# A change to a kernel

A Trainium2 kernel in raw Bass. Each change is traced through the code before it is run; then its result is given, and at the end why.

## The inputs

From the reference program:

~~~python
D_MODEL = 1024
BATCH = 1
SEQ = 512
DEPTH = 1
ROPE_THETA = 10000.0
NORM_EPS = 1e-6
Q_BLOCK = 128
DIFF_HEADS = 4
DIFF_HEAD_DIM = 64
DIFF_V_DIM = 2 * DIFF_HEAD_DIM
DIFF_WIDTH = DIFF_HEADS * DIFF_V_DIM
DIFF_QK_COLS = DIFF_HEADS * 2 * DIFF_HEAD_DIM
MLA_HEADS = 4
MLA_NOPE = 128
MLA_ROPE = 64
MLA_V = 128
MLA_Q_RANK = 384
MLA_KV_RANK = 256
MLA_WIDTH = MLA_HEADS * MLA_V
SPLIT_SIZES = (DIFF_QK_COLS, DIFF_QK_COLS, DIFF_WIDTH, DIFF_WIDTH,
               MLA_Q_RANK, MLA_KV_RANK, MLA_ROPE, MLA_WIDTH,
               D_MODEL, D_MODEL)
IN_COLS = sum(SPLIT_SIZES)
GRID_W = 64
CTX_LEN = 256
N_MIXERS = 2
N_HY_LAYERS = (DEPTH + N_MIXERS - 1) // N_MIXERS
N_ML_LAYERS = DEPTH // N_MIXERS
EPS = 1e-6
SHORT_W = 3
HY_EMB_BANDS = 16
HY_EMB_DIM = 1 + 2 * HY_EMB_BANDS
HY_FILTER_WIDTH = 64
HY_MAX_DECAY = math.log(1e-2) / 0.3
HY_MIN_DECAY = math.log(1e-2) / 1.5
ML_INNER = 2 * D_MODEL
ML_HEADS = 4
ML_HEAD_DIM = ML_INNER // ML_HEADS
ML_QKV_BLOCK = 4
def setup_inputs(seed=0):
    out = dict(first_inputs(seed))
    for name, value in second_inputs(seed + 1).items():
        if name != "x":
            out[name + "_2"] = value
    return out
def setup_inputs(seed=0):
    import zlib
    import numpy as np
    out = dict(_drawn_inputs(seed))
    spreads = {}
    factors = {'diff_lambda_q1': 8.0,
     'diff_lambda_k1': 5.835,
     'diff_lambda_q2': 200.0,
     'diff_lambda_k2': 2.683,
     'diff_subln': 4.235,
     'mla_q_norm': 8.0,
     'mla_kv_norm': 8.0,
     'mod_b_2': 3.383,
     'norm_g_2': 8.0,
     'final_g_2': 19.799,
     'hy_b_in_2': 8.0,
     'hy_sc_b_2': 8.0,
     'hy_f_b1_2': 8.0,
     'hy_f_b2_2': 7.698,
     'hy_f_b3_2': 7.082,
     'hy_freq_2': 8.0,
     'hy_b_out_2': 200.0,
     'ffn_conv_b_2': 59.027}
    for name, (base, spread) in spreads.items():
        noise = np.random.default_rng([zlib.crc32(name.encode()), seed]).standard_normal(out[name].shape)
        drawn = base * np.exp(spread * noise) if base else spread * noise
        out[name] = jnp.asarray(drawn.astype(out[name].dtype))
    for name, factor in factors.items():
        out[name] = (out[name] * factor).astype(out[name].dtype)
    return out
~~~

## The kernel

This version passes the check below. Parts that the changes do not touch are left out, as marked.

~~~python
from contextlib import ExitStack
import math
import numpy as np
import concourse.bass as bass
from concourse import mybir
F32 = mybir.dt.float32
BF16 = mybir.dt.bfloat16
F32R = mybir.dt.float32r
I32 = mybir.dt.int32
ALU = mybir.AluOpType
ACT = mybir.ActivationFunctionType
AX = mybir.AxisListType
P = 128
SEQ, D = 512, 1024
TT = SEQ // P
KD = D // P
NORM_EPS = 1e-6
HEADS = 4
HALF = 32
UNITS = 2 * HEADS
Q_RANK, KV_RANK = 384, 256
KQ, KKV = Q_RANK // P, KV_RANK // P
# ... lines 23 to 27 left out
ROWS, COLS = SEQ // 64, 64
# ... lines 29 to 33 left out
NF = SEQ // RES
# ... lines 35 to 41 left out
RING = 3
MASKED = 1e30
MOD_POOL_COLS = 128
MOD_POOL = 4 * D // MOD_POOL_COLS
MOD_DVE_COLS = 256
# ... lines 47 to 52 stand in the diff
PI_1 = 6.28125
PI_2 = float(np.float32(np.round((TWO_PI - PI_1) * 2 ** 20) / 2 ** 20))
PI_3 = float(np.float32(TWO_PI - PI_1 - PI_2))
ROUNDER = 1.5 * 2.0 ** 23
PI_BELOW = float(np.nextafter(np.float32(math.pi), np.float32(0)))
SMALL = {}
_at = 0
for _name, _n in (("ident", P), ("norm_in", KD), ("norm_g1", KD), ("norm_g2", KD), ("q_norm", KQ), ("kv_norm", KKV),
                  ("hy_b_in", 24), ("hy_sc_w", 72), ("hy_sc_b", 24), ("conv_w", 9 * KF), ("conv_b", KF),
                  ("cond", KD), ("mod_b", 4 * KD), ("minus_t", TT), ("f_b", 3), ("freq", 1), ("subln", 1)):
    SMALL[_name] = slice(_at, _at + _n)
# ... lines 64 to 67 left out
for _name, _n in (("pos_emb", SEQ), ("f_w1", FW), ("f_w2", FW), ("f_w3", 2 * FW)):
    EARLY[_name] = slice(_at, _at + _n)
# ... lines 70 to 73 left out
for _name, _n in (("inv_freq", HALF), ("lam", 4 * 64)):
    ROWED[_name] = slice(_at, _at + _n)
# ... lines 76 to 88 left out
NET_AFTER = (2, 4, 7)
PIECES = 4
def slot_of(c):
    return RING - 1 if c == C_FOUT else (c if c < C_FOUT else c - 1) % (RING - 1)
def build_program(nc, x_d, pos_d, stream_d, mod_d, mod_b_d, small_d, early_d, rowed_d, masks_d,
# ... lines 94 to 96 left out
    def sem(name):
        if name not in sems:
            sems[name] = ctx.enter_context(nc.semaphore(name))
        return sems[name]
    with ctx:
# ... lines 102 to 104 left out
        def sb_twice(name, shape, places=None):
# ... lines 106 to 108 left out
            if places is None:
# ... lines 110 to 114 left out
        def part(ap):
# ... lines 116 to 120 left out
        hT = sb_twice("hT", [P, KD, SEQ])
# ... lines 122 to 133 left out
        bank = [ctx.enter_context(nc.psum_tensor(f"bank{i}", [P, 512], F32))[:, :] for i in range(8)]
        def at(kb, n, tiles=None):
            ap = arena[:, int(kb * 256):int(kb * 256) + n]
            return ap if tiles is None else ap.rearrange("p (a b) -> p a b", a=tiles)
# ... lines 138 to 141 left out
        qT = at(0, 2048, HEADS)
        kT = at(8, 2048, HEADS)
        dv = at(16, 2048, TT)
        qn = at(24, 2048, HEADS)
        kn = at(32, 2048, HEADS)
        mv = at(40, 2048, TT)
        qrT = at(48, 1024, 2)
        krT = at(52, 512)
        early = at(54, N_EARLY)
# ... lines 151 to 157 stand in the diff
        qr = at(85, 1024, TT)
        dgate = at(75, 2048, TT)
        mgate = at(83, 2048, TT)
        modw_dve = [at(65, 2048, KD), at(75, 2048, KD)]
# ... lines 162 to 171 left out
        sgd = at(91, KD * SEQ, KD)
        sgm = at(32, KD * SEQ, KD)
# ... lines 174 to 182 left out
        norm_half = [at(79, 512)[0:1, :], row[0:1, SEQ:D]]
# ... lines 184 to 189 left out
        h3T = row[:, 0:SEQ]
        rope_tmp = row[:, SEQ:D]
# ... lines 192 to 199 left out
        x0c = at(0, KD * SEQ, KD)
# ... lines 201 to 206 left out
        def y_high(k):
            return zT[:, k, 512:1024] if k < 4 else hT[:, k, :]
        def hyz_bank(i):
            return 4 + i if i < PIECES else 4 + (i - PIECES) % 3
# ... lines 211 to 214 left out
        hid = at(0, KF * SEQ, KF)
        conv = [at(50 + 2 * i, 512) for i in range(2)]
        x_low = x_sb[:].rearrange("p a (b c) -> p (a b) c", c=SEQ)
        hT_low = at(54, KD * SEQ, KD)
        out_tok = [at(54 + 4 * i, D) for i in range(TT)]
        x4_squares = at(44, 512)
        hid_highs = at(70, 20 * SEQ, 20)
        def hid_high(k):
            return at(70 + 2 * k, 512) if k < 20 else hT[:, k - 20, :]
# ... lines 224 to 238 left out
        FIRST_UKV = len(pieces)
        pieces += [(C_UKV, j, "latk_done", 4 * (j + 1)) for j in range(2)]
        FIRST_MGATE = len(pieces)
        pieces += [(C_MGATE, j, "fill_done", 4) for j in range(4)]
        FIRST_GATE = len(pieces)
        pieces += [(C_GD0, j, "fill_done", j + 5) for j in range(4)]
        pieces += [((C_GD1, C_GM0, C_GM1)[j // 4], j % 4, "gate_done", j + 1) for j in range(12)]
        FIRST_PD = len(pieces)
        pieces += [(C_PD + j // 4, j % 4, "merge_done", 2 * (j + 1)) for j in range(8)]
        FIRST_WO = len(pieces)
# ... lines 249 to 256 left out
        FIRST_UP = len(pieces)
# ... lines 258 to 271 left out
        def piece_parts(p):
            c, j = pieces[p][0:2]
            high = ring[:, RING - 1, (p % PIECES) * PIECE:(p % PIECES + 1) * PIECE]
            if c in BY_TOKENS or c >= C_DOWN:
                n = 2 * (LAT_W if c in (C_LAT0, C_LAT1) else 512)
                return chunk(c)[:, j * n:(j + 1) * n], high[:, 0:n]
            if c == C_UQ:
                return chunk(c)[:, j * UQ_W:(j + 1) * UQ_W], high[:, 0:UQ_W]
            if c == C_UKV:
                return (chunk(c)[:, 0:KKV * UKV_W].rearrange("p (k f) -> p k f", k=KKV)[:, :, j * 512:(j + 1) * 512],
                        high.rearrange("p (k f) -> p k f", k=KKV))
            if c in (C_PD, C_PM):
                return (chunk(c).rearrange("p (k f) -> p k f", k=HEADS)[:, :, j * 2 * P:(j + 1) * 2 * P],
                        high.rearrange("p (k f) -> p k f", k=HEADS))
            return (chunk(c).rearrange("p (k f) -> p k f", k=KD)[:, :, j * P:(j + 1) * P],
                    high.rearrange("p (k f) -> p k f", k=KD))
# ... lines 288 to 297 left out
        NORM_BANK = (2, 3)
        N2_BANKS = (1, 2)
        N3_BANKS = (4, 5, 6, 7)
        def exps_before(u):
# ... lines 302 to 307 stand in the diff
        def squares_at(name, i):
            if name in ("x1", "x2"):
                return 13 + 2 * i + (name == "x2")
            return {"n1": 1, "lat": 5, "x3_left": 21, "x3": 25, "x4_left": 29, "x4": 33}[name] + i
        def mod_sum(j):
            return mod_back[:, j * P:(j + 1) * P]
        cq_low = chunk(C_UQ)[:, KQ * UQ_W:KQ * UQ_W + KQ * SEQ].rearrange("p (k t) -> p k t", k=KQ)
# ... lines 315 to 322 left out
        def _(sp):
            for m in range(TT):
                sp.dma_start(x_sb[:, m, :], x_d[m * P:(m + 1) * P, :]).then_inc(sem(f"x_in{m}"), 16)
            def load_chunk(c):
# ... lines 327 to 330 left out
                n = {C_UQ: KQ * UQ_W, C_UKV: KKV * UKV_W}.get(c, SLOT)
                sp.dma_start(chunk(c)[:, 0:n], stream_d[c][:, 0:n]).then_inc(sem(f"chunk_landed{slot_of(c)}"), 16)
            for p in range(PIECES):
                sp.dma_start(piece_parts(p)[0], stream_d[C_DQ][:, p * PIECE:(p + 1) * PIECE]).then_inc(sem(f"first_landed{p}"), 16)
# ... lines 335 to 359 left out
        def _(pe):
            held = {}
            def take(b, name, count):
                if b in held and held[b] != (name, count):
                    pe.wait_ge(sem(held[b][0]), held[b][1])
                held[b] = (name, count)
            def product(out, pairs):
                for n, (l, r) in enumerate(pairs):
                    ins = nc.tensor.matmul(out, l, r, start=n == 0, stop=n == len(pairs) - 1)
                return ins
            def product3(out, lefts, rights, start=True, stop=True, terms=((0, 0), (0, 1), (1, 0))):
                passes = [(part(l[i]), part(r[j])) for i, j in terms
                          for l, r in zip(lefts, rights)]
                for n, (l, r) in enumerate(passes):
                    ins = nc.tensor.matmul(out, l, r, start=start and n == 0, stop=stop and n == len(passes) - 1)
                return ins
# ... lines 376 to 379 left out
            def first_tiles(p, low_input, b0, name, tag, readers, turned, between=None, tile_end=None):
                turned(0)
                turned(1)
                for k in range(KD):
                    pe.wait_ge(sem(f"{tag}_high"), k + 1)
                    for i in range(PIECES):
                        low, high = piece_parts(p + i)
                        if k == 0:
                            pe.wait_ge(sem("piece_high"), p + i + 1)
# ... lines 389 to 394 left out
                for i in range(PIECES):
                    low, high = piece_parts(p + i)
                    pe.wait_ge(sem("piece_low"), p + i + 1)
# ... lines 398 to 405 left out
            def split_tile(p, low_input, b, name, out, count):
                pe.wait_ge(sem("piece_low"), p + 1)
                take(b, out, count)
                low, high = piece_parts(p)
                product3(bank[b], [(high[:, k, :], low[:, k, :]) for k in range(KD)],
                         [(hT[:, k, :], low_input[:, k, :]) for k in range(KD)]).then_inc(sem(name), 1)
# ... lines 412 to 424 left out
            def first_chunk():
                for k in range(KD):
                    pe.wait_ge(sem("n1_high"), k + 1)
                    if k % 2 == 0:
                        pe.wait_ge(sem("piece_high"), k // 2 + 1)
# ... lines 430 to 437 left out
                for q in range(PIECES):
                    pe.wait_ge(sem("piece_low"), q + 1)
                    pe.wait_ge(sem("input_split"), low_at("n1", 2 * q + 1))
                    low, high = piece_parts(q)
                    for m in range(TT):
                        tokens = slice(m * P, (m + 1) * P)
                        product3(bank[4 + m], [(hT[:, 2 * q + i, tokens], x_low[:, 2 * q + i, tokens]) for i in range(2)],
                                 [(high[:, i * 512:(i + 1) * 512], low[:, i * 512:(i + 1) * 512]) for i in range(2)],
                                 start=False, stop=q == PIECES - 1, terms=((0, 1), (1, 0))).then_inc(sem("in_done"), 1)
            def project_tokens(p, n_pieces, width, b0, name, held_by, inputs, high_part, low_part, by_tile=0,
                               between=None):
                def piece_product(q, m):
                    low, high = piece_parts(p + q)
                    tokens = slice(m * P, (m + 1) * P)
# ... lines 452 to 455 left out
                for q in range(n_pieces - by_tile):
                    pe.wait_ge(sem("piece_low"), p + q + 1)
                    inputs(q)
                    for m in range(TT):
                        if q == 0:
                            take(b0 + m, *held_by(m))
                        piece_product(q, m)
                    if q == 0 and between:
                        between()
                if by_tile:
                    pe.wait_ge(sem("piece_low"), p + n_pieces)
# ... lines 467 to 470 left out
            def hT_high(k):
                return hT[:, k, :]
            def x_low_k(k):
                return x_low[:, k, :]
# ... lines 475 to 482 left out
            def turn_roped(t):
                pe.wait_ge(sem("rope_out"), 4 * t + 4)
                for h in range(HEADS):
                    i = 4 * t + h
                    take(i % 4, "qk_out", i + 1)
# ... lines 488 to 494 left out
            take(0, "lat_out", 1)
            turn(0, [kr2[:, m, :] for m in range(TT)]).then_inc(sem("lat_turned"), 1)
            pe.wait_ge(sem("lat_scaled"), 2)
            for i in range(KQ + KKV):
                take((i + 1) % 4, "lat_low", i + 1)
                turn((i + 1) % 4, [lat[:, m, i * P:(i + 1) * P] for m in range(TT)]).then_inc(sem("lat_turned"), 1)
            def two_parts(piece, k, s):
                low, high = piece
                return (high[:, k, s], low[:, k, s]) if k is not None else (high[:, s], low[:, s])
            pe.wait_ge(sem("lat_low"), KQ)
            pe.wait_ge(sem("piece_low"), FIRST_UQ + KQ)
            uq = [piece_parts(FIRST_UQ + k) for k in range(KQ)]
            for m in range(TT):
                tokens = slice(m * P, (m + 1) * P)
                take(4 + m, "qr_out", m + 1)
                product3(bank[4 + m][:, 0:256], [(cqT[:, k, tokens], cq_low[:, k, tokens]) for k in range(KQ)],
                         [two_parts(w, None, slice(512, 768)) for w in uq]).then_inc(sem("latq_done"), 1)
            for h in range(HEADS):
                take(4 + h, "qn_out", h + 1)
                product3(bank[4 + h], [two_parts(w, None, slice(h * P, (h + 1) * P)) for w in uq],
                         [(cqT[:, k, :], cq_low[:, k, :]) for k in range(KQ)]).then_inc(sem("latq_done"), 1)
            pe.wait_ge(sem("lat_low"), KQ + KKV)
            pe.wait_ge(sem("piece_low"), FIRST_UKV + 1)
            ukv = [piece_parts(FIRST_UKV + j) for j in range(2)]
            for h in range(HEADS):
                take(4 + h, "latk_out", h + 1)
                product3(bank[4 + h], [two_parts(ukv[0], k, slice(h * P, (h + 1) * P)) for k in range(KKV)],
                         [(ckvT[:, k, :], ckv_low[:, k, :]) for k in range(KKV)]).then_inc(sem("latk_done"), 1)
            pe.wait_ge(sem("qr_out"), TT)
# ... lines 524 to 535 stand in the diff
                if u == 0:
                    pe.wait_ge(sem("qk_out"), 8)
                if u == HEADS:
                    pe.wait_ge(sem("latk_out"), 2 * HEADS)
                    pe.wait_ge(sem("qn_out"), HEADS)
                    pe.wait_ge(sem("qrT_out"), 2)
                done = exps_before(u + 1)
                for b in range(5):
                    take(b, "exp_out", done)
                halves = [(0, 3), (1, 1), (1, 3), (0, 2), (1, 2), (0, 1), (1, 0), (0, 0)]
                tiles = [(0, 3), (0, 2), (0, 1), (0, 0)] if latent else halves
                def place(a, i):
                    b, c = score_place(a, i)
                    return bank[b][:, c:c + (i + 1) * P], slice(i * P, (i + 1) * P), slice(0, (i + 1) * P)
                def opens(a, i):
                    return i >= 2 or i == 1 and (latent or a == 1)
                def closes(a, i):
                    return i == 3 or i == 0 or i == 1 and (latent or a == 0)
                for a, i in tiles:
                    out, q, keys = place(a, i)
                    if latent:
                        pair, half = key_half(h, i)
                        nc.tensor.matmul(out, qrT[half, pair, q], krT[half, keys], start=opens(a, i), stop=False)
                    else:
                        half = slice(64 * a, 64 * a + 64)
# ... lines 561 to 565 left out
                for a, i in tiles:
                    out, q, keys = place(a, i)
                    if latent:
                        nc.tensor.matmul(out, qn[:, h, q], kn[:, h, keys], start=False, stop=False)
                    ins = nc.tensor.matmul(out[:, q], masks[:, 0, :], masks[:, 1, :], start=False, stop=closes(a, i))
                ins.then_inc(sem("scores_done"), 1)
            def fill(u, first=True, last=True):
                b = 5
# ... lines 574 to 580 stand in the diff
                    for k in range(KD):
                        low, high = piece_parts(FIRST_MGATE + k // 2)
# ... lines 583 to 589 stand in the diff
                    ins = product3(bank[b], lefts, rights, start=False, terms=((0, 1),))
                else:
                    pe.wait_ge(sem("piece_low"), FIRST_GATE + u - 4 + 1)
                    low, high = piece_parts(FIRST_GATE + u - 4)
                    ins = product3(bank[b], [(high[:, k, :], low[:, k, :]) for k in range(KD)],
                                   [(hT[:, k, :], x_low[:, k, :]) for k in range(KD)])
                ins.then_inc(sem("fill_done"), 1)
            def values(u, between=None):
                latent, h = u >= HEADS, u % HEADS
                p1 = probs1[u % 2]
                def turn_probs(i):
                    b = 5 + i % 2
                    pe.wait_ge(sem("probs_ready"), 4 * u + i + 1)
                    take(b, "pT_out", 4 * u + i + 1)
                    turn(b, [p1[:, OFF[i] + j * P:OFF[i] + (j + 1) * P] for j in range(i + 1)]).then_inc(sem("p_turned"), 1)
                def weigh(i):
                    pe.wait_ge(sem("pT_out"), 4 * u + i + 1)
                    v = mv if latent else dv
                    if i == 0:
                        take(7, "o_read", u + 1)
                    product(bank[7][:, i * P:(i + 1) * P],
                            [(pT[i % 2][:, j * P:(j + 1) * P], v[:, j, h * P:(h + 1) * P])
# ... lines 612 to 632 stand in the diff
            values(0)
            fill(1)
            for u in range(1, UNITS - 1):
                scores(u + 1)
                values(u)
# ... lines 638 to 644 stand in the diff
                w = early[0:(EMB, FW, FW)[i], EARLY[f"f_w{i + 1}"]]
                if i:
                    pe.wait_ge(sem("net_out"), i)
                else:
                    pe.wait_ge(sem("early_in"), 16)
                x = early[0:EMB, EARLY["pos_emb"]] if i == 0 else net[0][0:FW, :]
                nc.tensor.matmul(bank[b][0:w.shape[1], :], w, x, start=True, stop=True).then_inc(sem("net_done"), 1)
            for i in range(1, 12):
                gate_tile(i)
                if i <= 2:
                    turn_output(UNITS - 3 + i)
                if i in NET_AFTER:
                    net_layer(NET_AFTER.index(i), 4)
            for i in range(2 * KD):
                o = ((qT, kT), (qn, dv))[i // KD]
                d = i % KD
                if d == 0:
                    pe.wait_ge(sem("oT_low"), (HEADS, UNITS)[i // KD])
                if i % 2 == 0:
                    pe.wait_ge(sem("piece_low"), FIRST_PD + i // 2 + 1)
                low, high = piece_parts(FIRST_PD + i // 2)
                c = slice(i % 2 * P, (i % 2 + 1) * P)
                take(d, "merge_out", i + 1)
                product3(bank[d], [(high[:, k, c], low[:, k, c]) for k in range(HEADS)],
                         [(o[0][:, k, :], o[1][:, k, :]) for k in range(HEADS)]).then_inc(sem("merge_done"), 1)
            def modulation(j):
                if j == 0:
# ... lines 672 to 674 left out
                    take(3, "modc_read", 1)
# ... lines 676 to 678 left out
                take(2, "modg_out", j + 1)
                nc.tensor.matmul(bank[2], ones_sq, mod_g[:, j // 2, (j % 2) * 512:(j % 2) * 512 + 512],
                                 start=True, stop=True).then_inc(sem("modg_done"), 1)
            def abs_norm(n):
                b = NORM_BANK[n]
                pe.wait_ge(sem("abs_step"), 4 * n + 4)
                take(b, "norm_read", n + 1)
                nc.tensor.matmul(bank[b][0:1, :], st(ONE), abs_sum[n], start=True, stop=True).then_inc(sem("norm_done"), 1)
            def wo_tile(i):
                n, m = i // TT, i % TT
                p, tokens, out = FIRST_WO + PIECES * n, slice(m * P, (m + 1) * P), bank[i % 2]
                lefts, rights = [], []
                for k in range(KD):
                    low, high = piece_parts(p + k // 2)
                    c = slice(512 * (k % 2), 512 * (k % 2) + 512)
                    lefts.append((hT[:, k, tokens], sgd[:, k, tokens]))
                    rights.append((high[:, c], low[:, c]))
                take(i % 2, "wo_out", i + 1)
                if m == 0:
                    for k in range(KD):
                        if n == 0:
                            pe.wait_ge(sem("sgd_high"), k + 1)
                        if k % 2 == 0:
                            pe.wait_ge(sem("piece_high"), p + k // 2 + 1)
                        product3(out, lefts[k:k + 1], rights[k:k + 1], start=k == 0, stop=False, terms=((0, 0),))
                    for low_left in (n, 1 - n):
                        for k in range(KD):
                            if low_left and n == 0:
                                pe.wait_ge(sem("sgd_low"), k + 1)
                            if not low_left and k % 2 == 0:
                                pe.wait_ge(sem("piece_low"), p + k // 2 + 1)
                            ins = product3(out, lefts[k:k + 1], rights[k:k + 1], start=False,
                                           stop=low_left != n and k == KD - 1, terms=((low_left, 1 - low_left),))
                    ins.then_inc(sem("wo_done"), 1)
                elif m < TT - 1:
                    product3(out, lefts, rights).then_inc(sem("wo_done"), 1)
                else:
                    for q in range(PIECES):
                        two = slice(2 * q, 2 * q + 2)
                        ins = product3(out, lefts[two], rights[two], start=q == 0, stop=q == PIECES - 1)
                        ins.then_inc(sem("wo_piece" if q < PIECES - 1 else "wo_done"), 1)
# ... lines 720 to 894 left out
            with nc.tensor.Fori(0, 2 * KF - first, 8) as done:
                for t in range(8):
                    i = first + t
                    pe.wait_ge(sem("piece_low"), done + (FIRST_UP + i + 1))
# ... lines 899 to 902 left out
                    low, high = piece_parts(FIRST_UP + i)
                    product3(bank[i % 8], [(high[:, k, :], low[:, k, :]) for k in range(KD)],
                             [(hT[:, k, :], hT_low[:, k, :]) for k in range(KD)]).then_inc(sem("up_done"), 1)
# ... lines 906 to 910 left out
        def _(act):
            def wait(name, count):
                act.wait_ge(sem(name), count)
            def copy(out, in_):
                return nc.scalar.activation(out, in_, ACT.Copy)
            def split_high(p, past=0):
                if p < PIECES:
                    wait(f"first_landed{p}", 16)
                else:
                    chunk_landed(act, pieces[p][0], 4 * past)
                if p >= PIECES:
                    name, count = piece_done(p - PIECES)
                    wait(name, 2 * past + count)
                low, high = piece_parts(p)
                copy(part(high), low).then_inc(sem("piece_high"), 1)
# ... lines 926 to 938 left out
            for k in range(KD):
                wait("n1_turned", k + 1)
                nc.scalar.activation(part(hT[:, k, :]), bank[k % 4], ACT.Identity, scale=sm("norm_in", k)).then_inc(sem("n1_high"), 1)
                if k in (1, 3):
                    split_high(2 + k // 2)
            nc.scalar.activation(st(CSILU, KD), small[:, SMALL["cond"]], ACT.Silu).then_inc(sem("cond_ready"), 1)
# ... lines 945 to 947 left out
            def net_out(i):
                wait("net_angle", i + 1)
                rows = slice(0, FW if i < 2 else P)
                nc.scalar.activation(net[0][rows, :], net[1][rows, :], ACT.Sin).then_inc(sem("net_out"), 1)
                if i == 2:
                    wait("net_out", 3)
                    copy(part(h3T), net[0]).then_inc(sem("net_out"), 1)
            def input_out(i):
                wait("in_done", in_done_at(i))
                m = i % 4
                if i < 12:
                    copy(dv[:, m, :], in_bank(i)).then_inc(sem("in_out"), 1)
                else:
                    c = LAT_W * (i // 4 - 3)
                    copy(lat[:, m, c:c + LAT_W], in_bank(i)[:, 0:LAT_W]).then_inc(sem("in_out"), 1)
            def qk_out(i):
# ... lines 964 to 966 left out
                else:
                    ins = copy(kT[:, i - 4, :], bank[i - 4])
                ins.then_inc(sem("qk_out"), 1)
            for p in range(4, 15):
                split_high(p)
# ... lines 972 to 975 left out
            for p in range(15, 20):
                split_high(p)
            for i in range(12, 16):
                input_out(i)
            for p in range(20, 24):
                split_high(p)
# ... lines 982 to 991 left out
            for k in range(KQ):
                split_high(FIRST_UQ + k)
            for m in range(TT):
                wait("dgate_done", tile_done(4, m))
                nc.scalar.activation(dgate[:, m, :], bank[4 + m], ACT.Silu).then_inc(sem("dgate_out"), 1)
            for i in range(1 + KQ + KKV):
                wait("lat_turned", i + 1)
                b = bank[i % 4]
                if i == 0:
                    ins = copy(krT, b)
                elif i <= KQ:
                    ins = nc.scalar.activation(part(cqT[:, i - 1, :]), b, ACT.Identity, scale=sm("q_norm", i - 1))
                else:
                    ins = nc.scalar.activation(part(ckvT[:, i - 1 - KQ, :]), b, ACT.Identity, scale=sm("kv_norm", i - 1 - KQ))
                ins.then_inc(sem("lat_out"), 1)
            split_high(FIRST_UKV)
            for h in range(HEADS):
                wait("latq_done", TT + h + 1)
                nc.scalar.activation(qn[:, h, :], bank[4 + h], ACT.Identity, scale=-MLA_SCALE).then_inc(sem("qn_out"), 1)
            split_high(FIRST_UKV + 1)
            for h in range(HEADS):
                wait("latk_done", h + 1)
                copy(kn[:, h, :], bank[4 + h]).then_inc(sem("latk_out"), 1)
# ... lines 1015 to 1028 stand in the diff
                    if a == 1 and u >= 1:
                        wait("probs_ready", 4 * u)
                    for i in range(TT):
                        b, c = score_place(a, i)
                        n = (i + 1) * P
                        p = (probs2 if a else probs1[u % 2])[:, OFF[i]:OFF[i] + n]
                        nc.scalar.activation(p, bank[b][:, c:c + n], ACT.Exp, bias=sums[:, base + 4 * a + i:base + 4 * a + i + 1],
                                             scale=-1.0,
                                             accum_out=sums[:, base + 8 + 4 * a + i:base + 9 + 4 * a + i]).then_inc(sem("exp_out"), 1)
# ... lines 1038 to 1045 left out
            def fill_out(u):
                wait("fill_done", u + 1)
                copy(mgate[:, u, :] if u < 4 else sgd[:, u - 4, :], bank[5]).then_inc(sem("fill_out"), 1)
            def probs_out(u):
                for i in range(TT):
# ... lines 1051 to 1054 left out
                    copy(pT[i % 2][:, 0:(i + 1) * P], bank[5 + i % 2][:, 0:(i + 1) * P]).then_inc(sem("pT_out"), 1)
            def output_out(u):
                wait("o_turned", u + 1)
                if u >= HEADS:
                    copy(dv[:, u % HEADS, :], bank[6])
                    copy(part(qn[:, u % HEADS, :]), bank[6]).then_inc(sem("oT_out"), 1)
                    return
                if u == 0:
# ... lines 1063 to 1069 stand in the diff
                if u + 1 < UNITS:
# ... lines 1071 to 1085 stand in the diff
            wait("mod_pool_done", MOD_POOL)
            for i in range(12):
                if i - 2 in NET_AFTER:
                    net_out(NET_AFTER.index(i - 2))
                split_high(FIRST_GATE + 8 + i)
                wait("gate_done", i + 1)
                dst = sgd[:, 4 + i, :] if i < 4 else sgm[:, i - 4, :]
                nc.scalar.activation(dst, bank[i % 4], ACT.Sigmoid).then_inc(sem("gate_out"), 1)
                if i in (1, 2):
                    output_out(UNITS - 3 + i)
# ... lines 1096 to 1098 left out
            wait("o_ready", UNITS)
            wait("mod_spilled", 16 * MOD_POOL // 2)
            act.dma_start(bias_row, rows_d[3:4, :]).then_inc(sem("filter_rows_in"), 16)
            wait("gate_done", 12)
            for m in range(TT):
                act.dma_start(x_sb[:, m, :], x_d[m * P:(m + 1) * P, :]).then_inc(sem(f"x_in{m}"), 16)
            split_high(FIRST_PD + 4)
# ... lines 1106 to 1110 left out
            for p in range(FIRST_PD + 5, FIRST_PD + 8):
                split_high(p)
            def wout_split(n):
                wait("wout_sum", 2 * n + 2)
                copy(part(wout_high[n]), wout[n]).then_inc(sem("wout_high"), 1)
            for d in range(KD):
                if d < KD - 1:
                    wait("merge_out", KD + d + 1)
                if d == KD - 1:
                    split_high(FIRST_WO + PIECES - 1)
                    wait("merge_out", KD + d + 1)
                copy(part(hT[:, d, :]), sgd[:, d, :]).then_inc(sem("sgd_high"), 1)
                if d in (1, 3, 5):
                    split_high(FIRST_WO + d // 2)
# ... lines 1125 to 1141 left out
            def modg_copy(j):
                wait("modg_done", j + 1)
                copy(mod_g[:, j // 2, (j % 2) * 512:(j % 2) * 512 + 512], bank[2]).then_inc(sem("modg_out"), 1)
# ... lines 1145 to 1183 left out
            def spec_copy(n):
# ... lines 1185 to 1187 left out
                copy(spec_y, bank[1]).then_inc(sem("spec_copied"), 1)
                wait("spec_done", 4 * n + 3)
                out, b = (spec_cg, 2) if n in K_SPEC else (spec_v, 3)
                copy(out, bank[b]).then_inc(sem("spec_copied"), 1)
# ... lines 1192 to 1217 left out
            def z_out(c):
                wait("z_turned", c + 1)
                copy(zT[:, :, c * P:(c + 1) * P], bank[7].rearrange("p (a b) -> p a b", a=RES)).then_inc(sem("zT_out"), 1)
            def y_high_out(k):
# ... lines 1222 to 1226 left out
                copy(part(y_high(k)), x0c[:, k, :]).then_inc(sem("y_high"), 1)
# ... lines 1228 to 1278 left out
            def hid_high_out(j):
# ... lines 1280 to 1282 left out
                copy(part(hid_high(j)), hid[:, j, :]).then_inc(sem("hid_high"), 1)
            def up_step(j, past=0):
                split_high(FIRST_UP + 2 * j + 4, past)
                if j >= 2:
                    wait("hid_out", past + (j - 1))
                    copy(part(hid_highs)[:, past + (j - 2), :], hid[:, past + (j - 2), :]).then_inc(sem("hid_high"), 1)
# ... lines 1289 to 1291 left out
            def silu(j, past=0):
                wait("conv_done", past + j)
                c = conv[(j - 1) % 2]
                nc.scalar.activation(c, c, ACT.Silu).then_inc(sem("silu_out"), 1)
# ... lines 1296 to 1322 left out
        def _(pool):
            steps = [0]
            def wait(name, count):
                pool.wait_ge(sem(name), count)
# ... lines 1327 to 1347 left out
            def load_dve(j):
                if j == 0:
                    wait("pT_out", 4 * UNITS)
                    wait("pv_done", 4 * UNITS)
                elif j == 1:
                    wait("o_ready", UNITS)
# ... lines 1354 to 1364 left out
            def subtract(low, high):
                return nc.gpsimd.tensor_tensor(part(low), low, part(high), ALU.subtract)
            def split_low(p, past=0):
                wait("piece_high", past + (p + 1))
                subtract(*piece_parts(p)).then_inc(sem("piece_low"), 1)
# ... lines 1370 to 1374 left out
            for j in range(MOD_POOL):
# ... lines 1376 to 1385 left out
                if j % 2:
                    pool.dma_start(mod_spill_d[:, (j - 1) * C:(j + 1) * C], mod_part[:]).then_inc(sem("mod_spilled"), 16)
                if j + 2 < MOD_POOL:
                    load_pool(j + 2)
# ... lines 1390 to 1395 stand in the diff
                    if j == ROOTS_AFTER[1 + h]:
                        head_roots(h)
            link(nc.gpsimd.memset(mod_g[:], 0.0))
            pool.dma_start(mod_g[0:1, :, :].rearrange("p a b -> p (a b)"), mod_b_d).then_inc(sem("mod_b_in"), 16)
            load_dve(0)
            load_dve(1)
            wait("o_turned", UNITS)
# ... lines 1403 to 1427 left out
            for d in range(KD):
                wait("sgd_high", d + 1)
                subtract(sgd[:, d, :], hT[:, d, :]).then_inc(sem("sgd_low"), 1)
# ... lines 1431 to 1435 left out
            for p in range(FIRST_WO + PIECES, FIRST_HYZ):
                split_low(p)
# ... lines 1438 to 1443 left out
            for p in range(FIRST_HYZ, FIRST_HYZ + PIECES):
                split_low(p)
            for i in range(16):
                if i and i % 2 == 0:
                    z_product(i // 2 - 1)
                split_low(FIRST_HYZ + PIECES + i)
            z_product(7)
            for i in range(4):
                split_low(FIRST_HYX + PIECES + i)
            for k in range(4):
                split_low(FIRST_HYO + k)
# ... lines 1455 to 1457 left out
            for p in range(FIRST_HYO + PIECES, FIRST_UP + 2):
                split_low(p)
# ... lines 1460 to 1466 left out
            def up_step(j, past=0):
                split_low(FIRST_UP + 2 * j + 4, 2 * past)
                if j >= 2:
                    wait("hid_high", past + (j - 1))
                    low = hid[:, past + (j - 2), :]
# ... lines 1472 to 1490 left out
        def _(dve):
            steps = [0]
            V = nc.vector
            def wait(name, count):
                dve.wait_ge(sem(name), count)
# ... lines 1496 to 1499 left out
            def split_low(p):
                wait("piece_high", p + 1)
                low, high = piece_parts(p)
                V.tensor_tensor(part(low), low, part(high), ALU.subtract).then_inc(sem("piece_low"), 1)
# ... lines 1504 to 1539 left out
            def net_layer(i):
                wait("net_done", i + 1)
                if i:
                    wait("net_out", i)
                parts = FW if i < 2 else P
                a, k, r = net[2][0:parts, :], net[3][0:parts, :], net[1][0:parts, :]
                V.tensor_scalar(a, bank[4][0:parts, :], sm("f_b", i, parts), sm("freq", 0, parts), ALU.add,
                                ALU.mult).then_inc(sem("net_read"), 1)
                wait("net_read", i + 1)
                wrap(r, a, k, 0).then_inc(sem("net_angle"), 1)
# ... lines 1550 to 1562 left out
            def rope_tile(out, src, m, groups, past=0):
                o3 = src.rearrange("p (g c) -> p g c", c=HALF)
                t3 = rope_tmp[:, 0:groups * 64].rearrange("p (g two c) -> p two g c", two=2, c=HALF)
                s4 = src.rearrange("p (g two c) -> p two g c", two=2, c=HALF)
# ... lines 1567 to 1573 left out
            def rope_key():
                def by_pair(t):
                    return t.rearrange("p m (two c) -> p m two c", two=2)
# ... lines 1577 to 1579 left out
                t4 = rope_tmp[:, 0:TT * 64].rearrange("p (m two c) -> p m two c", m=TT, two=2)
# ... lines 1581 to 1586 left out
            for p in range(4, 8):
                split_low(p)
            for i in range(8):
# ... lines 1590 to 1592 left out
                split_low(8 + i)
            for p in range(16, 24):
                split_low(p)
# ... lines 1596 to 1606 left out
            for k in range(KQ):
                split_low(FIRST_UQ + k)
            for i in range(KQ + KKV):
                high, low, norm = (cqT, cq_low, sm("q_norm", i)) if i < KQ else (ckvT, ckv_low, sm("kv_norm", i - KQ))
                k = i % KQ
                wait("lat_out", i + 2)
                V.scalar_tensor_tensor(out=part(low[:, k, :]), in0=bank[(i + 1) % 4], scalar=norm, in1=part(high[:, k, :]),
                                       op0=ALU.mult, op1=ALU.subtract).then_inc(sem("lat_low"), 1)
            for m in range(TT):
                wait("latq_done", m + 1)
                if m:
                    wait("qr_out", m)
                rope_tile(qr[:, m, :], bank[4 + m][:, 0:256], m, 4, 64 * (m % 2)).then_inc(sem("qr_out"), 1)
# ... lines 1620 to 1627 stand in the diff
                wait("scores_done", u + 1)
                def maximum(a, i):
                    b, c = score_place(a, i)
                    o = base + 4 * a + i
                    return V.tensor_reduce(sums[:, o:o + 1], bank[b][:, c:c + (i + 1) * P], AX.X, ALU.min)
                for i in range(TT):
                    ins = maximum(0, i)
                if not latent:
                    ins = maximum(1, 1)
                ins.then_inc(sem("neg_max"), 1)
                if not latent:
# ... lines 1639 to 1641 left out
            def combine(u):
# ... lines 1643 to 1645 left out
                if u >= HEADS:
# ... lines 1647 to 1655 left out
                for i in range(TT):
                    s = slice(OFF[i], OFF[i] + (i + 1) * P)
# ... lines 1658 to 1667 left out
            def gate_output(u):
                h, o = u % HEADS, o_tok[u % 2]
                wait("o_read", u + 1)
                if u < HEADS:
# ... lines 1672 to 1676 left out
                else:
                    wait("mgate_ready", 1)
                    g = mgate
                V.tensor_tensor(o, o, g[:, :, h * P:(h + 1) * P], ALU.mult).then_inc(sem("o_ready"), 1)
            def split_output(u):
                high, low = ((qn, dv) if u >= HEADS else (qT, kT))
                high, low = high[:, u % HEADS, :], low[:, u % HEADS, :]
# ... lines 1684 to 1689 stand in the diff
                output(u)
                combine(u + 1)
                if u:
# ... lines 1693 to 1701 stand in the diff
            gate_output(UNITS - 1)
            split_output(UNITS - 3)
            wait("mod_b_in", 16)
            wait("cond_ready", 1)
            for p in range(FIRST_GATE + 6, FIRST_PD + 4):
# ... lines 1707 to 1714 stand in the diff
            V.tensor_tensor(part(h3T[FW:P, :]), net[0][FW:P, :], part(h3T[FW:P, :]), ALU.subtract).then_inc(sem("h3_ready"), 1)
            wait("gate_out", 12)
            wait("sgd_ready", 1)
            for d in range(KD):
                wait("merge_done", d + 1)
                V.tensor_tensor(sgd[:, d, :], sgd[:, d, :], bank[d], ALU.mult).then_inc(sem("merge_out"), 1)
                if d % 2:
                    split_low(FIRST_PD + 4 + d // 2)
            for d in range(KD):
# ... lines 1724 to 1727 left out
                if d in (3, 5):
                    split_low(FIRST_WO + (d - 3) // 2)
            split_low(FIRST_WO + 2)
            split_low(FIRST_WO + 3)
# ... lines 1732 to 1749 left out
            def bias_tap(n):
                s = slice(n * 512, n * 512 + 512)
# ... lines 1752 to 1762 left out
            def add_wo(i):
                n, m = i // TT, i % TT
                s = slice(n * 512, n * 512 + 512)
# ... lines 1766 to 1830 left out
            def input_low(tag, x):
                for k in range(KD):
                    wait(f"{tag}_full", k + 1)
                    V.tensor_tensor(part(x[:, k, :]), x[:, k, :], part(hT[:, k, :]), ALU.subtract).then_inc(sem("input_split"), 1)
# ... lines 1835 to 2071 left out
def kernel(**inputs):
# ... lines 2073 to 2094 left out
    ukv = a["w_ukv"][0].reshape(KV_RANK, HEADS, 256)
# ... lines 2096 to 2170 left out
~~~

## The check

Each version is built for the chip and then run in the instruction-level simulator with its race detector on. The run must end, and the outputs must be finite and agree with the reference within bounds. A version can fail by a data race, a semaphore race, a deadlock, NaN or inf, wrong values, a read of memory that it has not written, or a refusal by the build. The simulator fills memory that was never written with NaN and refuses most reads of bytes that still belong to an earlier tile.

## Change 1, to the kernel above

~~~diff
--- before.py
+++ after.py
@@ -47,6 +47,7 @@
 MOD_AFTER = (9, 11, 13, 15, 16, 17, 18, 19)
 ROOTS_AFTER = (11, 22, 24, 26, 28)
 LOWS_AFTER = 18
+GATE_PIECES = ((), (), (0,), (1,), (2, 3), (4,), (5,), ())
 UQ_W, UKV_W = 768, 1024
 MOD_DVE = 2 * D // MOD_DVE_COLS
 TWO_PI = 2.0 * math.pi
@@ -151,7 +152,7 @@
         net = [at(57 + 2 * i, 512) for i in range(4)]
         lat = at(54, TT * 704, TT)
         cqT = at(91, KQ * SEQ, KQ)
-        ckv_low = at(65, KKV * SEQ, KKV)
+        ckv_low = at(89, 4096, KKV)[:, :, 0:SEQ]
         ckvT = at(71, KKV * SEQ, KKV)
         roped = [at(75, 2048, TT), at(83, 2048, TT)]
         kr2 = at(83, TT * P, TT)
@@ -302,6 +303,8 @@
             return 8 * min(u, HEADS) + 4 * max(u - HEADS, 0)
         def maxima_at(u):
             return 2 * u + 2 if u < HEADS else 2 * HEADS + u - HEADS + 1
+        def mv_bank(m):
+            return bank[5 + m % 3]
         def key_half(h, i):
             at_head = h if i % 2 == 0 else (h - 1) % HEADS
             return at_head // 2, slice(at_head % 2 * 64, at_head % 2 * 64 + 64)
@@ -524,12 +527,6 @@
             for b in range(2):
                 take(b, "qrT_out", b + 1)
                 turn(b, [qr[:, m, b * P:(b + 1) * P] for m in range(TT)]).then_inc(sem("qr_turned"), 1)
-            pe.wait_ge(sem("piece_low"), FIRST_UKV + 2)
-            for m in range(TT):
-                tokens = slice(m * P, (m + 1) * P)
-                take(4 + m, "latk_out", HEADS + m + 1)
-                product3(bank[4 + m], [(ckvT[:, k, tokens], ckv_low[:, k, tokens]) for k in range(KKV)],
-                         [two_parts(ukv[1], k, slice(0, 512)) for k in range(KKV)]).then_inc(sem("latk_done"), 1)
             pe.wait_ge(sem("constants_in"), 48)
             def scores(u):
                 latent, h = u >= HEADS, u % HEADS
@@ -574,7 +571,6 @@
                 if first:
                     take(b, "fill_out", u + 1)
                 if u < 4:
-                    pe.wait_ge(sem("piece_high"), FIRST_MGATE + 4)
                     tokens = slice(u * P, (u + 1) * P)
                     lefts = [(hT[:, k, tokens], x_low[:, k, tokens]) for k in range(KD)]
                     rights = []
@@ -583,7 +579,10 @@
                         c = slice(512 * (k % 2), 512 * (k % 2) + 512)
                         rights.append((high[:, c], low[:, c]))
                     if first:
-                        product3(bank[b], lefts, rights, stop=False, terms=((0, 0), (1, 0)))
+                        for q in range(PIECES):
+                            pe.wait_ge(sem("piece_high"), FIRST_MGATE + q + 1)
+                            two = slice(2 * q, 2 * q + 2)
+                            product3(bank[b], lefts[two], rights[two], start=q == 0, stop=False, terms=((0, 0), (1, 0)))
                     if not last:
                         return
                     pe.wait_ge(sem("piece_low"), FIRST_MGATE + 4)
@@ -612,21 +611,42 @@
                              for j in range(i + 1)]).then_inc(sem("pv_done"), 1)
                 turn_probs(0)
                 turn_probs(1)
+                if between:
+                    between(0)
                 weigh(0)
                 turn_probs(2)
                 weigh(1)
                 turn_probs(3)
                 if between:
-                    between()
+                    between(1)
                 weigh(2)
                 weigh(3)
             def turn_output(u):
                 pe.wait_ge(sem("o_ready"), u + 1)
                 take(6, "oT_out", u + 1)
                 turn(6, [o_tok[u % 2][:, m, :] for m in range(TT)]).then_inc(sem("o_turned"), 1)
-            def gate_tile(i):
-                split_tile(FIRST_GATE + 4 + i, x_low, i % 4, "gate_done", "gate_out", i + 1)
+            def gate_tile(i, part=None):
+                p, b = FIRST_GATE + 4 + i, i % 4
+                if part is None:
+                    split_tile(p, x_low, b, "gate_done", "gate_out", i + 1)
+                    return
+                low, high = piece_parts(p)
+                pairs = ([(high[:, k, :], low[:, k, :]) for k in range(KD)],
+                         [(hT[:, k, :], x_low[:, k, :]) for k in range(KD)])
+                if part == 0:
+                    pe.wait_ge(sem("piece_high"), p + 1)
+                    take(b, "gate_out", i + 1)
+                    product3(bank[b], *pairs, stop=False, terms=((0, 0),))
+                else:
+                    pe.wait_ge(sem("piece_low"), p + 1)
+                    product3(bank[b], *pairs, start=False, terms=((0, 1), (1, 0))).then_inc(sem("gate_done"), 1)
             scores(0)
+            pe.wait_ge(sem("piece_low"), FIRST_UKV + 2)
+            for m in range(TT):
+                tokens = slice(m * P, (m + 1) * P)
+                take(5 + m % 3, "latk_out", HEADS + m + 1)
+                product3(mv_bank(m), [(ckvT[:, k, tokens], ckv_low[:, k, tokens]) for k in range(KKV)],
+                         [two_parts(ukv[1], k, slice(0, 512)) for k in range(KKV)]).then_inc(sem("latk_done"), 1)
             fill(0, last=False)
             scores(1)
             fill(0, first=False)
@@ -638,7 +658,7 @@
                 if u >= 2:
                     turn_output(u - 2)
                 fill(u + 1)
-            values(UNITS - 1, lambda: gate_tile(0))
+            values(UNITS - 1, lambda part: gate_tile(0, part))
             turn_output(UNITS - 3)
             def net_layer(i, b):
                 take(b, "net_read", i + 1)
@@ -1015,14 +1035,13 @@
             for b in range(2):
                 wait("qr_turned", b + 1)
                 nc.scalar.activation(qrT[:, b, :], bank[b], ACT.Identity, scale=-MLA_SCALE).then_inc(sem("qrT_out"), 1)
-            for m in range(TT):
+            def mv_out(m):
                 wait("latk_done", HEADS + m + 1)
-                copy(mv[:, m, :], bank[4 + m]).then_inc(sem("latk_out"), 1)
-                split_high(FIRST_MGATE + m)
-            def exps(u):
+                copy(mv[:, m, :], mv_bank(m)).then_inc(sem("latk_out"), 1)
+            def exps(u, maps=(0, 1)):
                 latent = u >= HEADS
                 base = 32 * (u % 2)
-                for a in range(1 if latent else 2):
+                for a in maps[0:1] if latent else maps:
                     wait("neg_max", maxima_at(u) - (not latent and a == 0))
                     if a == 0 and u >= 2:
                         wait("p_turned", 4 * (u - 1))
@@ -1063,7 +1082,14 @@
                     wait("subln_ready", 1)
                 nc.scalar.activation(kT[:, u, :], bank[6], ACT.Identity, scale=st(SUBLN))
                 nc.scalar.activation(part(qT[:, u, :]), bank[6], ACT.Identity, scale=st(SUBLN)).then_inc(sem("oT_out"), 1)
-            exps(0)
+            for m in range(3):
+                split_high(FIRST_MGATE + m)
+            exps(0, (0,))
+            mv_out(0)
+            exps(0, (1,))
+            for m in range(1, TT):
+                mv_out(m)
+            split_high(FIRST_MGATE + 3)
             fill_out(0)
             for u in range(UNITS):
                 probs_out(u)
@@ -1071,15 +1097,14 @@
                     exps(u + 1)
                     if u < HEADS:
                         output_squares(u)
-                    fill_out(u + 1)
-                if u == 3:
-                    nc.scalar.activation(mgate, mgate, ACT.Silu).then_inc(sem("mgate_ready"), 1)
                 if u >= 2:
                     output_out(u - 2)
-                if 2 <= u < UNITS - 1:
-                    split_high(FIRST_GATE + u - 2)
-                if u == UNITS - 2:
-                    split_high(FIRST_GATE + u - 1)
+                for p in GATE_PIECES[u]:
+                    split_high(FIRST_GATE + p)
+                if u == HEADS:
+                    nc.scalar.activation(mgate, mgate, ACT.Silu).then_inc(sem("mgate_ready"), 1)
+                if u + 1 < UNITS:
+                    fill_out(u + 1)
             act.dma_start(early, early_d).then_inc(sem("early_in"), 16)
             split_high(FIRST_GATE + 6)
             split_high(FIRST_GATE + 7)
@@ -1390,6 +1415,7 @@
                 if j == ROOTS_AFTER[0]:
                     latent_roots()
                 if j == LOWS_AFTER:
+                    wait("latk_done", HEADS + 1)
                     split_low(FIRST_MGATE + 2)
                     split_low(FIRST_MGATE + 3)
                 for h in range(HEADS):
@@ -1620,8 +1646,6 @@
             split_low(FIRST_UKV)
             split_low(FIRST_UKV + 1)
             V.tensor_scalar(st(SUBLN), sm("subln", 0), 1.0 - LAMBDA_INIT, None, ALU.mult).then_inc(sem("subln_ready"), 1)
-            for p in range(FIRST_MGATE, FIRST_MGATE + 2):
-                split_low(p)
             def maxima(u):
                 latent = u >= HEADS
                 base, maps = 32 * (u % 2), 1 if latent else 2
@@ -1684,6 +1708,8 @@
                 wait("oT_out", u + 1)
                 V.tensor_tensor(part(low), low, part(high), ALU.subtract).then_inc(sem("oT_low"), 1)
             maxima(0)
+            for p in range(FIRST_MGATE, FIRST_MGATE + 2):
+                split_low(p)
             combine(0)
             for u in range(UNITS - 1):
                 maxima(u + 1)
@@ -1693,9 +1719,8 @@
                     gate_output(u - 1)
                 if u >= 3:
                     split_output(u - 3)
-                if u >= 2:
-                    split_low(FIRST_GATE + u - 2)
-            split_low(FIRST_GATE + UNITS - 3)
+                for p in GATE_PIECES[u]:
+                    split_low(FIRST_GATE + p)
             gate_output(UNITS - 2)
             split_output(UNITS - 4)
             output(UNITS - 1)
@@ -1707,8 +1732,8 @@
                 split_low(p)
                 if p in (FIRST_GATE + 8, FIRST_GATE + 9):
                     split_output(p - FIRST_GATE + UNITS - 10)
-                if p - FIRST_GATE - 8 in NET_AFTER:
-                    net_layer(NET_AFTER.index(p - FIRST_GATE - 8))
+                if p - FIRST_GATE - 7 in NET_AFTER:
+                    net_layer(NET_AFTER.index(p - FIRST_GATE - 7))
                 if p - FIRST_GATE in MOD_AFTER:
                     mod_chunk(MOD_AFTER.index(p - FIRST_GATE))
             wait("net_out", 4)
~~~

### Trace

1. Hunks in order.
- `GATE_PIECES`: new table of which gate pieces are split at each u.
- `ckv_low`: from 65–69 KiB to the first 512 floats of each half of `at(89, 4096, KKV)`.
- `mv_bank`: banks 5 + m % 3.
- PE: the mv product goes from before `scores(0)` to after it, and from banks 4–7 to banks 5, 6, 7, 5.
- `fill`: the first part goes piece by piece on `piece_high`.
- `values`: `between` is called twice; `gate_tile` gets a `part`.
- ACT: `mv_out`, and `exps` with `maps`; new prologue; in the u loop, gate splits and silu precede `fill_out`.
- Pool: `wait("latk_done", HEADS + 1)`.
- DVE: MGATE lows after `maxima(0)`; `GATE_PIECES`; `net_layer` one p earlier.

2. Where does `ckv_low` land? One KiB is 256 floats. 4096 floats in two halves start at 89 and 97 KiB, so the tiles are 89–91 and 97–99. `cqT` is 91–97, `qr` 85–89 and `kr2` 83–85: disjoint. `roped[1]` is 83–91 and was read by `turn_roped`, which PE issues before the lat turns. The DVE write follows `wait("lat_out", i + 2)`, which ACT gives after `lat_turned`; matmuls finish in program order, so that WAR closes. `mgate[:, 3]` is 89–91 and `sgd[:, 3]` is 97–99, written by `fill_out(3)` and `fill_out(7)`, each behind a `fill_done` that PE issues after the mv product. Each tile's two bytes ranges are written by the DVE loop (i = 3, 4 give k = 0, 1) before `lat_low` 5, on which PE waits. Most of lines 162–189 are left out, so a further tenant of 97–99 may not be shown. `sgd[:, 3]` is written before `wait("mod_pool_done", MOD_POOL)`, so no buffer that Pool's modulation loop uses to its end can sit there.

3. Do the exps, now ahead of the mv product, overwrite its inputs? The places of `probs1`, `probs2` and `pT` are left out. `load_dve(0)` into 65–73 waits for `pT_out` 32 and `pv_done` 32, which suggests `pT` lies there and may touch `ckvT` at 71–75. `pT` is first written in `probs_out(0)`, after `mv_out(3)` has waited for `latk_done` 8 on the same engine. The probs are written in `exps(0)`, before that. Their bytes are not printed; moving `ckv_low` off 65–69 fits a clash there that this change removes.

4. PSUM for the mv product. Held before it: 5 is `("latk_out", 2)`, 6 is 3, 7 is 4, from the kn tiles. m = 0, 1, 2 wait for those counts; m = 3 takes bank 5, held `("latk_out", 5)`, so it waits for `mv_out(0)`. `scores(0)` takes bank 4, held `("latk_out", 1)`, and its banks 0–4 do not meet 5–7. `fill(0)` takes 5, held `("latk_out", 8)`. `turn_probs(1)` takes 6 (count 6) and `weigh(0)` takes 7 (count 7). No two engines share a bank unordered.

5. Does that chain deadlock? ACT: splits MG0–2, `exps(0, (0,))`, `mv_out(0)`, `exps(0, (1,))`, `mv_out(1..3)`, split MG3, `fill_out(0)`. The MG2 split's ring place belonged to UKV0 (`latk_done` 4), given by kn before `scores(0)`; MG3's to UKV1 (`latk_done` 8). `exps(0, (0,))` needs `neg_max` 1, which needs `scores_done` 1: PE has issued `scores(0)` first. `mv_out(0)` needs `latk_done` 5, which needs only kn copies and `piece_low` UKV + 2. `exps(0, (1,))` needs `neg_max` 2. `fill(0)` then waits for `piece_high` MG + 1 to MG + 4, the last following `latk_done` 8, already issued. `scores(1)` waits for `exp_out` 8. No cycle.

6. `piece_low` has two incrementers. Could Pool's MG2 stand in for DVE's UKV1 and let PE past UKV + 2 early? `piece_high` MG + 3 now arrives before the mv product, so it could; the added `wait("latk_done", HEADS + 1)` needs m = 0 done, which PE issues after that wait. That closes it. MG + 1 to MG + 3 have no printed waiter; MG + 4 needs all four. GATE0's split waits for `fill_done` 4, later than MG + 4. Pool's new wait at j = 18 depends on nothing Pool does at later j.

7. Is `fill(0)` the same sum? q = 0 starts, q = 1 to 3 do not, and terms (0,0), (1,0) use only `high` on the right, so unsplit lows are not read. `scores(1)` between uses banks 0–4. The final part, `start=False`, adds (0,1) and stops. Bank 5 is not touched between.

8. Gate pieces. ACT u = 2 splits 0, waiting for `fill_done` 4: PE's `fill(3)` ends its u = 2 and needs `turn_output(0)`, whose `o_ready` 1 comes from DVE's u = 1. ACT's `output_out(0)` before it needs `o_turned` 1 and `subln_ready` 1. u = 3 splits 1; u = 4 splits 2, 3 (MG2, MG3: `fill_done` 4); u = 5 splits 4 (`fill_done` 5, PE's u = 3); u = 6 splits 5 (`fill_done` 6, PE's u = 4). DVE follows the same table, and the totals 0–5 match the old ones. PE's needs: `fill(4)` piece 0, `fill(5)` piece 1, `fill(6)` piece 2, `fill(7)` piece 3, each low from an earlier DVE u. `fill_out(u + 1)` stays before `probs_out(u + 1)`, so PE's `take(5)` on `fill_out` is met.

9. Silu of `mgate`: the last `fill_out(3)` is at ACT's u = 2, the silu at u = 4. The first reader is `gate_output(4)` in DVE's u = 5, behind `mgate_ready`. ACT's u = 4 waits on nothing that late.

10. `gate_tile(0, part)`: the name `part` shadows the view function only inside `gate_tile`, and `product3` keeps its own. Part 0 waits for `piece_high` GATE + 5 (ACT u = 5), takes bank 0 against the last exps, and runs (0,0). Part 1 waits for `piece_low` GATE + 5 (DVE u = 5), adds (0,1) and (1,0), then increments `gate_done` once. Between them only banks 5, 6, 7 are written.

11. `net_layer` now at p = GATE + 9, 11, 14. First: `net_done` 1 follows PE's `gate_tile(2)` (piece 6 low, done) and `turn_output(7)`, which needs `oT_out` 7 from ACT's i = 1; met. Second: `net_done` 2 follows `gate_tile(4)` (piece 8, DVE p = 8) and `net_out` 1 at ACT's i = 4, which needs `net_angle` 1 from p = 9. Third: `gate_tile(7)` needs piece 11 (p = 11) and `net_out` 2 at ACT's i = 6, from p = 11; p = 14 itself needs the split at i = 6, after `net_out(1)`. No cycle. The `net` tiles (57–65) are written after `net_done` 1, so after every `turn_probs`.

12. Weighing: no printed line yields a fault. The riskiest accesses are `ckv_low` at 97–99, and Pool's MG2 increment, closed by `wait("latk_done", HEADS + 1)`. The hidden arena places leave a remainder of doubt, mostly of a data race. The forecast is that the version passes.

Verdict before the run: it passes the check (chance of passing: 83 in 100).

### Result

The version passed the check. It also gave the right result on a Trainium2 chip.

## Why change 1 passed

A near version failed with a semaphore race:

~~~text
SemaphoreRace: Pool (I-6559) increments semaphore 133:piece_low from 31 to 32 and is not ordered after PE (I-1080)'s wait for it >= 29, which can be met by DVE (I-7376) (incremented it to 29) and also by this update: on hardware the wait may pass after either.
~~~

From that version to this one:

~~~diff
--- before.py
+++ after.py
@@ -153,5 +153,5 @@
         lat = at(54, TT * 704, TT)
         cqT = at(91, KQ * SEQ, KQ)
-        ckv_low = at(65, KKV * SEQ, KKV)
+        ckv_low = at(89, 4096, KKV)[:, :, 0:SEQ]
         ckvT = at(71, KKV * SEQ, KKV)
         roped = [at(75, 2048, TT), at(83, 2048, TT)]
@@ -1416,4 +1416,5 @@
                     latent_roots()
                 if j == LOWS_AFTER:
+                    wait("latk_done", HEADS + 1)
                     split_low(FIRST_MGATE + 2)
                     split_low(FIRST_MGATE + 3)
~~~

`piece_low` is one count fed by DVE and Pool. The mv product waits for `FIRST_UKV + 2`, meaning that DVE has split the second UKV piece. Formerly ACT's `split_high(FIRST_MGATE + m)` followed `wait("latk_done", HEADS + m + 1)`, so Pool's `split_low(FIRST_MGATE + 2)`, which waits for that piece's `piece_high`, came after the product's wait. The change moves the first three of these splits ahead of `exps(0, (0,))`. The third then needs only `latk_done` 4, from the kn tiles. Pool could add its one to DVE's 28 and make 29 while UKV1's low part is unsplit.

The near version shows this: Pool's step "from 31 to 32" is not ordered after PE's wait "for it >= 29". If the pieces run on from 24, as the split loops suggest, 29 is `FIRST_UKV + 2` and 32 is `FIRST_MGATE + 3`, so the pair is likely the mv wait and Pool's first MGATE split. The added `wait("latk_done", HEADS + 1)` holds Pool until the first mv product, which PE issues behind that wait, has completed. DVE's own later increments follow UKV1's in its program order. The rule behind the message: an increment that could also meet a wait must be ordered after it, or after the increments that the wait counted.

The trace in hindsight. The forecast was right. Step 6 decided it: it named Pool's MG2 increment, the earlier `piece_high`, and the added wait that closes it, which is the near version's message in advance.

Recounted and right: `ckv_low` at 89–91 and 97–99, held counts 2, 3, 4 for banks 5, 6, 7, ring places `latk_done` 4 and 8, `net_layer` at `FIRST_GATE` + 9, 11, 14.

Steps 2 and 3 rested on left-out places (tenants of 97–99, the probs). The pass settles for the checker that nothing clashes there now. Step 3's guess that a probs clash drove the move from 65–69 stays unproved: the near version, still at 65, reported only the semaphore race.

To carry over. When splits are moved ahead of a block whose waits used to delay them, and two engines increment one counting semaphore, list every earlier wait on that count and check that the other engine's increments are ordered after it, or after the increments that it counts.
